# A change to a kernel

A Trainium2 kernel in raw Bass. Each change is traced through the code before it is run; then its result is given, and at the end why.

## The inputs

From the reference program:

~~~python
D_MODEL = 1024
BATCH = 1
SEQ = 256
DEPTH = 2
N_META = 16
BLK = 128
PAD = BLK - N_META
ROPE_THETA = 10000.0
EPS = 1e-6
NEG = -1e30
FOX_HEADS = 8
FOX_DH = 64
MLA_HEADS = 8
MLA_NOPE = 64
MLA_ROPE = 32
MLA_V = 64
MLA_QLORA = 384
MLA_KVLORA = 256
SWA_HEADS = 8
SWA_KV_HEADS = 2
SWA_DH = 64
WINDOW = 128
BRANCH_W = 512
N_BRANCH = 3
SPLIT_SIZES = (
    FOX_HEADS * FOX_DH, FOX_HEADS * FOX_DH, FOX_HEADS * FOX_DH, FOX_HEADS, BRANCH_W,
    MLA_QLORA, MLA_KVLORA, MLA_ROPE, BRANCH_W,
    SWA_HEADS * SWA_DH, SWA_KV_HEADS * SWA_DH, SWA_KV_HEADS * SWA_DH, BRANCH_W,
    N_BRANCH * D_MODEL,
)
N_IN = sum(SPLIT_SIZES)
MIX_W = D_MODEL // 4
N_BRANCH_2 = 4
CHUNK = 64
ROPE_BASE = 10000.0
CONV_K = 4
RET_HEADS = 4
RET_DK = MIX_W // RET_HEADS
RET_DV = MIX_W // RET_HEADS
SSD_HEADS = 4
SSD_P = MIX_W // SSD_HEADS
SSD_N = 128
SSD_GROUPS = 2
SSD_CONV_CH = MIX_W + 2 * SSD_GROUPS * SSD_N
GLA_HEADS = 4
GLA_DK = MIX_W // (2 * GLA_HEADS)
GLA_DV = MIX_W // GLA_HEADS
def setup_inputs(seed=0):
    out = dict(first_inputs(seed))
    for name, value in second_inputs(seed + 1).items():
        if name != "x":
            out[name + "_2"] = value
    return out
def setup_inputs(seed=0):
    import zlib
    import numpy as np
    out = dict(_drawn_inputs(seed))
    spreads = {}
    factors = {'norm_g': 3.106,
     'g_cq': 8.0,
     'g_ckv': 6.299,
     'sinks': 5.607,
     'ret_norm_g_2': 20.437,
     'ssd_conv_b_2': 3.099,
     'ssd_norm_g_2': 11.948,
     'gla_b_alpha_2': 3.5,
     'gla_norm_g_2': 21.0,
     'ml_conv_b_2': 7.532,
     'ml_b_i_2': 64.0,
     'ml_norm_g_2': 22.315,
     'final_norm_g_2': 7.742,
     'ffn_norm_g_2': 6.651}
    for name, (base, spread) in spreads.items():
        noise = np.random.default_rng([zlib.crc32(name.encode()), seed]).standard_normal(out[name].shape)
        drawn = base * np.exp(spread * noise) if base else spread * noise
        out[name] = jnp.asarray(drawn.astype(out[name].dtype))
    for name, factor in factors.items():
        out[name] = (out[name] * factor).astype(out[name].dtype)
    return out
~~~

## The kernel

This version passes the check below. Parts that the changes do not touch are left out, as marked.

~~~python
from contextlib import ExitStack
import numpy as np
import concourse.bass as bass
from concourse import mybir
F32 = mybir.dt.float32
F32R = mybir.dt.float32r
U32 = mybir.dt.uint32
ALU = mybir.AluOpType
ACT = mybir.ActivationFunctionType
AX = mybir.AxisListType
P = 128
D = 1024
# ... lines 13 to 21 left out
NSLOT = 4
NHIGH = 2
# ... lines 24 to 27 left out
FF = 2816
EXPERTS = 8
NF = FF // P
# ... lines 31 to 38 left out
def constants():
    f = np.float32
    cols, parts = {}, []
    def put(name, a):
        full = np.zeros((P, a.shape[1]), f)
        full[:a.shape[0]] = a
        at = sum(x.shape[1] for x in parts)
        cols[name] = (at, a.shape[1])
        parts.append(full)
# ... lines 48 to 64 left out
    shared = sum(x.shape[1] for x in parts)
# ... lines 66 to 75 left out
    first = sum(x.shape[1] for x in parts)
# ... lines 77 to 86 left out
    for s in LV:
        levels.append(((i[:, None] // (2 * s) == i[None, :] // (2 * s)) & (i[:, None] // s % 2 == 0)
# ... lines 89 to 91 left out
def build(nc, a, consts, out, events):
    ccols, _, c_shared, c_first = constants()
    with ExitStack() as ctx:
# ... lines 95 to 101 left out
        first_block = max(c_first - c_shared + 36 * TA, 6144 + NF * SEQ)
        at_tail = -(-(at_ring + first_block + sum(n for _, n in ccols.values()) - c_first + 620) // 8) * 8
        with nc.sbuf_tensor("below_ring", [P, at_ring - n_low], F32):
            with nc.sbuf_tensor("memr_ring", [P, at_tail - at_ring], F32R) as memr_ring:
# ... lines 106 to 119 left out
        def carve(*shape):
            n = int(np.prod(shape))
            top[0] += n
            first = top[0] - n
            assert top[0] <= limit and (first >= n_low or top[0] <= n_low), (first, n, limit)
            if first < n_low:
                return shaped(mem_low[:, first:top[0]], shape)
            return shaped(mem_high[:, first - n_low:top[0] - n_low], shape)
        def carve_both(*shape):
            v = carve(*shape)
            lo = top[0] - int(np.prod(shape))
            if lo < n_low:
                return v, shaped(memr[:, lo:top[0]], shape)
            if lo >= at_tail:
                return shaped(mem_tail[:, lo - at_tail:top[0] - at_tail], shape), \
                    shaped(memr_tail[:, lo - at_tail:top[0] - at_tail], shape)
            return v, shaped(memr_ring[:, lo - at_ring:top[0] - at_ring], shape)
        def high_places(*shape):
            _, v = carve_both(*shape)
            return v.bitcast(F32), v
        wring, wring_r = zip(*[carve_both(SLOT) for _ in range(NSLOT)])
        hring, hring_r = zip(*[high_places(SLOT) for _ in range(NHIGH)])
        ring_end = top[0]
        at_h = top[0]
        h, hl = carve_both(KT, TA)
        at_hh = top[0]
        hf, hh = high_places(KT, TA)
# ... lines 147 to 155 left out
        asc = carve(4, TA)
# ... lines 157 to 166 left out
        gates, gates_r = carve_both(24, TA)
        zs, zs_r = carve_both(12, TA)
# ... lines 169 to 177 left out
        sm = [carve(432) for _ in range(2)]
        ptm = [carve(W2B) for _ in range(2)]
        ptx = [carve(TA) for _ in range(2)]
        assert top[0] <= at_sq + KT * TA
        late = asc.rearrange("p a b -> p (a b)")
# ... lines 183 to 185 left out
        T = SEQ
        c_all = sum(n for _, n in ccols.values())
        gates2, gates2_r = carve_both(32, T)
# ... lines 189 to 206 left out
        aw = [carve(W2B) for _ in range(2)]
        seg = [carve(W2B) for _ in range(2)]
# ... lines 209 to 213 left out
        roots = carve(7, T)
        top[0] = at_xbc
        lx = [carve(T) for _ in range(2)]
        lq = [carve(T) for _ in range(2)]
        lk = [carve(T) for _ in range(2)]
        o2 = sq[:, :, 0:T]
# ... lines 220 to 237 stand in the diff
        hi_f, hi_r = zip(*[high_places(2048) for _ in range(HI)])
        for _ in range(1):
            v, v_r = carve_both(2048)
            raw.append(v)
            raw_r.append(v_r)
        assert top[0] <= after_z
        top[0] = 0
        for _ in range(1):
            v, v_r = carve_both(2048)
            raw.append(v)
            raw_r.append(v_r)
        assert len(raw) == RAW
        he_f, he_h = zip(*[high_places(KT, CAP) for _ in range(2)])
        he_l = [high_places(KT, CAP)[1] for _ in range(2)]
        act_f, act_h = high_places(2, 2 * CAP)
        act_l = high_places(2, 2 * CAP)[1]
        act_e = carve(2, 2 * P)
        gt_r = high_places(T)[1]
        pall_f, pall_r = zip(*[high_places(2, CAP) for _ in range(2)])
        htok_f, htok_h = high_places(2, D)
        htok_l = high_places(2, D)[1]
# ... lines 259 to 261 left out
        ye_f, ye_h = high_places(D)
        ye_l = high_places(D)[1]
        assert top[0] <= n_low
        picked = asc.rearrange("p a b -> p (a b)")[:, 0:D]
# ... lines 266 to 269 left out
        SB = banks[2:4]
        TB = banks[4:6]
# ... lines 272 to 280 left out
        def sig(name, *key, by=1):
            s = family(name)
            counts[name] += by
            new[(name, *key)] = counts[name]
            value_of[0] = s, counts[name]
            return s, by
        def at(name, *key):
            return family(name), events.get((name, *key), 1)
# ... lines 289 to 324 left out
        def pput(name, n):
            pcol[name] = sum(k for _, k in pcol.values()), n
            assert sum(pcol[name]) <= par.shape[1], pcol[name]
# ... lines 328 to 330 left out
        def vecs(names, src, n):
# ... lines 332 to 334 left out
            param_dmas.append((par[:, c:c + n * len(names)].rearrange("p (r n) -> p r n", n=n),
                               src.rearrange("r (n p) -> p r n", p=P)))
        def smalls(name, src, n):
# ... lines 338 to 340 left out
            param_dmas.append((par[0:n, c:c + DEPTH], src.rearrange("l p -> p l")))
# ... lines 342 to 347 left out
        for l in range(DEPTH):
            pput(f"sinks{l}", 8)
            c = pcol[f"sinks{l}"][0]
            param_dmas.append((par[:, c:c + 8], a["sinks"][l:l + 1].broadcast_to((P, 8))))
# ... lines 352 to 370 left out
        for l in range(DEPTH):
            pput(f"d{l}", 2)
            c = pcol[f"d{l}"][0]
            for hd in range(4):
                param_dmas.append((par[64 * (hd % 2):64 * (hd % 2) + 64, c + hd // 2:c + hd // 2 + 1],
# ... lines 376 to 378 left out
            param_dmas.append((par[0:16, c:c + P], a["gla_w_alpha_2"][l]))
# ... lines 380 to 384 left out
        param_dmas.append((par[:, c:c + 64].rearrange("p (k c) -> p k c", k=KT),
# ... lines 386 to 391 left out
        rope_no = {name: i for i, (name, _) in enumerate(R)}
# ... lines 393 to 415 left out
        def pv2(pe, l, i):
# ... lines 417 to 426 left out
            for bank, lhs in ((OB, lambda t: vtok[:, m, t, 64 * hd:64 * hd + 64]), (XB, lambda t: const("ones")[:, 0:64])):
                if bank is OB or m == 3:
                    for t, c, i0 in ((0, 0, 0), (1, 256, P)):
                        ins = pe.matmul(bank[o0:o0 + 64, i0:T], lhs(t), w[:, c:c + T - i0],
                                        start=(t == 0), stop=(t == 1), skip_group_check=True)
            if hd % 2:
                if m == 3:
                    ins = pe.matmul(XB[:, 256:512], const("selpair", 4)[:, (hd // 2) * P:(hd // 2 + 1) * P],
                                    rowe[0:4, :], start=True, stop=True, skip_group_check=True)
# ... lines 436 to 449 left out
        YB = [*SB, *TB]
        UB = [(XB, OB), (ACC[0], ACC[1])]
        STEPS = [(2 * c, 2) for c in range(10)] + [(20, 1), (21, 1)]
        def up_parts(F, m):
            c, (f0, nf) = next((c, s_) for c, s_ in enumerate(STEPS) if s_[0] <= F < s_[0] + s_[1])
            raw = mring[c % 3][:, 2048 * m:2048 * m + KT * nf * P].rearrange("p (k c) -> p k c", k=KT)
            rest = (v[:, KT * P * m:KT * P * (m + 1)].rearrange("p (k c) -> p k c", k=KT)
# ... lines 457 to 474 stand in the diff
                    if F >= 2:
                        pe.wait_ge(*at("up_free", F - 2))
                    if F == 2:
                        pe.wait_ge(*at("raw_moved", 0))
                        pe.wait_ge(*at("raw_moved", 1))
                    if F == 1:
# ... lines 481 to 489 left out
                    for m, k, i in order:
                        if F == 0 and (m, k, i) == (0, 0, 1):
                            total(TB[1], ("ffn", l), sq[:, 0, :], T)
                        _, _, _, high, low = up_parts(F, m)
                        w_, h_, event = ((high, src[0], "h_high"), (high, src[1], "h_ready"), (low, src[0], None))[i]
# ... lines 495 to 498 left out
                        ins = pe.matmul(UB[F % 2][m][:, 0:T], w_[:, k, :], h_[:, k, 0:T],
# ... lines 500 to 505 left out
        def transposes(pe, g):
# ... lines 507 to 513 left out
            for qt, (q0, nq) in enumerate(TT):
# ... lines 515 to 523 left out
        def pv_pair(pe, g):
# ... lines 525 to 531 left out
            for t, nk, q0 in ((0, META, lo), (1, P, META), (2, P, META + P)):
                for i in range(2):
                    v, v0 = ((vf, 64 * (hd + i)), (vm, 64 * (hd + i)), (vw, 64 * (hd // 4)))[kind]
                    rhs = (ptx[(g + i) % 4][0:META, lo:], ptm[(g + i) % 4][:, 0:256], ptm[(g + i) % 4][:, 256:384])[t]
                    ins = pe.matmul(OB[64 * i:64 * i + 64, q0:TA], v[0:nk, t, v0:v0 + 64], rhs,
                                    start=(t == 0), stop=(t == 2), skip_group_check=True)
# ... lines 538 to 558 left out
        def gained(k):
            return (asc, tsc)[k // 4][:, k % 4, 0:T]
        token_root, token_scale = route[:, 17, 8:10], route[:, 17, 10:12]
        def moe_pe(pe, gemm, open_group):
# ... lines 563 to 576 left out
            for t in range(2):
                for c in range(2):
                    for k in range(4):
                        ins = pe.transpose(YB[2 * t + c][:, k * P:(k + 1) * P], gained(4 * c + k)[:, t * P:(t + 1) * P],
# ... lines 581 to 612 left out
            def up(p, g):
# ... lines 614 to 618 left out
                for half in range(2):
                    n = up_tile(g, half)
                    pe.wait_ge(family("m_split"), p * TILES + n + 1)
                    for k in range(4):
                        kk = 4 * half + k
                        for i, (h_, w_) in enumerate(((he_h, hi_r[n % HI]), (he_h, raw_r[n % RAW]), (he_l, hi_r[n % HI]))):
                            ins = pe.matmul(ACC[g % 2][0:CAP, :], h_[e % 2][:, kk, :], w_[:, 512 * k:512 * k + 512],
# ... lines 626 to 633 left out
            def down(p, d):
# ... lines 635 to 640 left out
                for f in range(2):
                    for half in range(2):
                        at_ = f * D + 512 * half
                        for i, (a_, w_) in enumerate(((act_h, hi_r[n % HI]), (act_h, raw_r[n % RAW]), (act_l, hi_r[n % HI]))):
                            ins = pe.matmul(SB[half][0:CAP, :], a_[:, d % 2, f * CAP:(f + 1) * CAP], w_[:, at_:at_ + 512],
# ... lines 646 to 684 left out
        def moe_sync(sp):
            def body(p):
                for g in range(UPS + 2):
                    parts = [(g, half) for half in range(2)] if g < UPS else []
                    for s_, j in parts + ([(g - 2, 2)] if g >= 2 else []):
                        n = up_tile(s_, j) if j < 2 else down_tile(s_)
                        sp.wait_ge(family("m_done"), p * TILES + n + 1)
                        sp.dma_start(raw[n % RAW], a["moe"][s_ // HALF, s_ % HALF, j]).then_inc(family(f"m_raw{n % RAW}"), 16)
            turns(sp, body)
        def moe_act(act):
            A, cp = nc.scalar.activation, nc.scalar.copy
            act.wait_ge(*at("token_sums", 0))
            A(token_root, XB[:, 0:2], ACT.Sqrt, bias=eps[:, 0:1], scale=1.0 / D).then_inc(*sig("token_root", 0))
# ... lines 698 to 705 left out
            def high(p, n):
                act.wait_ge(family(f"m_raw{n % RAW}"), p * (16 * TILES // RAW) + 16 * (n // RAW + 1))
                act.wait_ge(*tile_done(p, n - HI))
                cp(hi_r[n % HI], raw[n % RAW]).then_inc(family("m_high"), 1)
# ... lines 710 to 713 left out
            def picked_out(p, e):
                for j in range(2):
                    act.wait_ge(family("m_picked"), p * 2 * EXPERTS + 2 * e + j + 1)
                    cp(picked[0:CAP, 512 * j:512 * j + 512], (XB, OB)[j][0:CAP, :]).then_inc(family("m_picked_out"), 1)
# ... lines 718 to 722 left out
            def y_high(p, e):
                act.wait_ge(*tile_done(p, down_tile(HALF * e + HALF - 1)))
                for j in range(2):
                    cp(ye_h[0:CAP, 512 * j:512 * j + 512], SB[j][0:CAP, :]).then_inc(family("m_y_high"), 1)
            def body(p):
                for s in range(UPS + 2):
# ... lines 729 to 744 left out
                    if c == 0 and e:
                        act.wait_ge(family("m_gt_full"), p * EXPERTS + e)
                        cp(gt_r[0:CAP, :], XB[0:CAP, 0:T]).then_inc(family("m_gt"), 1)
# ... lines 748 to 751 left out
                    if s >= 2:
                        act.wait_ge(family("m_turned"), p * UPS + s - 1)
                        cp(act_h[:, s % 2, :], TB[s % 2][:, 0:2 * CAP]).then_inc(family("m_act_high"), 1)
# ... lines 755 to 758 left out
        def moe_dve(dve, st):
            V = nc.vector
            S3, TS, TTn = V.scalar_tensor_tensor, V.tensor_scalar, V.tensor_tensor
# ... lines 762 to 820 left out
            def low(p, n):
                dve.wait_ge(family("m_high"), p * TILES + n + 1)
                TTn(raw_r[n % RAW], raw[n % RAW], hi_f[n % HI], ALU.subtract).then_inc(family("m_split"), 1)
            def he_low(p, e, j):
# ... lines 825 to 827 left out
                TTn(he_l[e % 2][:, 4 * j:4 * j + 4, :], (XB, OB)[j][:, 0:4 * CAP].rearrange("p (k c) -> p k c", k=4),
                    he_f[e % 2][:, 4 * j:4 * j + 4, :], ALU.subtract).then_inc(family("m_he"), 1)
# ... lines 830 to 835 left out
            def y_low(p, e):
                for j in range(2):
                    part = slice(512 * j, 512 * j + 512)
                    dve.wait_ge(family("m_y_high"), p * 2 * EXPERTS + 2 * e + j + 1)
                    TTn(ye_l[0:CAP, part], SB[j][0:CAP, :], ye_f[0:CAP, part], ALU.subtract).then_inc(family("m_y_low"), 1)
# ... lines 841 to 890 left out
        def _(pe):
# ... lines 892 to 912 left out
            def split_pieces(src, kt, c, cuts):
# ... lines 914 to 917 left out
                high, low = hring_r[(len(splits) - 1) % NHIGH], wring_r[n % NSLOT]
                return n, first, *(v[:, 0:kt * c].rearrange("p (k c) -> p k c", k=kt) for v in (high, low))
            seen = [-1]
            def gemm3(name, ch, c0, m, operands, out, slots=tuple(range(KT)), key=None, src=(hh, hl)):
                n, first, high, low = ch
# ... lines 923 to 932 left out
                for k, i in order:
                    w_, h_, event = kinds[i]
# ... lines 935 to 945 left out
            def gemm3_two(names, ch, cols, m, lo, n, key, src=(hh, hl), between=None):
                first, high, low = ch[1:]
# ... lines 948 to 953 left out
                for part in ((0, 1), (2,)):
                    if part == (2,) and between:
                        between()
                    for name, bank, c0 in zip(names, two, cols):
                        for k in range(KT):
                            for i in part:
                                w_, h_, event = kinds[i]
# ... lines 961 to 993 left out
            for l in range(DEPTH):
# ... lines 995 to 1114 left out
                phase_end.append(len(tiles))
# ... lines 1116 to 1121 left out
            for l in range(DEPTH):
# ... lines 1123 to 1172 left out
                def gate_units(n):
                    for _ in range(n):
# ... lines 1175 to 1210 left out
                for k, (mat, feature_tiles) in enumerate(NORMS):
                    gemm(("ssm", l, k), [(const(mat), squ[:, t, :]) for t in feature_tiles], lambda b: b[:, 0:T])
                gate_units(3)
                for n in range(4):
                    ch = split_pieces(a["w_branch_2"][l, n], 2, D, (0, 512, D))
# ... lines 1216 to 1222 left out
                phase_end.append(len(tiles))
# ... lines 1224 to 1239 left out
            for c in range(2):
                pe.wait_ge(*at(("act_gained", "dve_gained")[c]))
                for t in range(2):
                    for k in range(4):
                        ins = pe.transpose(YB[2 * t + c][:, k * P:(k + 1) * P], h2[:, 4 * c + k, t * P:(t + 1) * P],
# ... lines 1245 to 1247 left out
        def _(sp):
            def ring_chunk(n):
                if n >= NSLOT:
                    sp.wait_ge(*at(*last_use[n - NSLOT]))
                for o, k, c, src in chunks[n]:
                    sp.dma_start(wring[n % NSLOT][:, o:o + k * c].rearrange("p (k c) -> p k c", k=k), src)\
                        .then_inc(*sig(f"w_loaded{n % NSLOT}", n, by=16))
# ... lines 1255 to 1261 stand in the diff
                                 w[0][:, lo:hi].rearrange("(k p) c -> p k c", p=P)).then_inc(*sig(f"mlp_w13_{c % 3}", c, by=16))
                sp.dma_start(mring[c % 3][:, 4096:4096 + nf * D].rearrange("p (k c) -> p k c", k=nf),
                             a["ffn_w2_2"][0][lo:hi, :].rearrange("(k p) c -> p k c", p=P))\
                    .then_inc(*sig(f"mlp_w2_{c % 3}", c, by=16))
            xs = gates.rearrange("p a b -> p (a b)")
            sp.dma_start(cs[:, 0:P], consts[:, 0:P]).then_inc(*sig("tables", by=16))
            sp.dma_start(xs[0:META, 0:D], a["meta_tokens"]).then_inc(*sig("x_loaded", 0, by=16))
            for t in range(2):
                sp.dma_start(xs[:, (t + 1) * D:(t + 2) * D], a["x"][0, t * P:(t + 1) * P, :])\
# ... lines 1271 to 1273 left out
            for n in range(mid):
                if n == 1:
                    sp.dma_start(cs[:, P:c_shared], consts[:, P:c_shared]).then_inc(*sig("tables_rest", by=16))
                if n == params2_from[0]:
                    sp.wait_ge(*at("o_full", 12 * DEPTH - 1))
                    sp.wait_ge(*at("y_ready", 12 * DEPTH - 1))
                ring_chunk(n)
                if n >= params2_from[0]:
                    for dst, src in later[:6]:
                        sp.dma_start(dst, src, allow_slow_non_contiguous=True)\
# ... lines 1284 to 1286 left out
            sp.wait_ge(*at("mix_done", 0))
            for c in range(12):
                if c == 2:
                    sp.wait_ge(*at("up1", 1))
                    for i in range(2):
                        sp.wait_ge(*at("raw_moved", i))
                mlp_step(c)
            sp.wait_ge(*at("up1", NF - 1))
            for n in range(mid, len(chunks)):
                ring_chunk(n)
            moe_sync(sp)
            for t in range(2):
                for c in range(2):
                    sp.wait_ge(*at(("act_scaled", "dve_scaled")[t], c))
                    sp.dma_start(out[0, t * P:(t + 1) * P, 512 * c:512 * c + 512], ytok[:, t, 512 * c:512 * c + 512])\
                        .then_inc(*sig("out_stored", by=16))
            sp.wait_ge(*at("out_stored"))
        @block.gpsimd
        def _(pool):
# ... lines 1306 to 1310 left out
            for i, n in ((2, 384), (3, 256)):
                pl(pool.memset(eps[:, i:i + 1], EPS * n / D))
# ... lines 1313 to 1340 left out
        def _(act):
            A, cp = nc.scalar.activation, nc.scalar.copy
            st = Steps(act, "act_own")
            for i, (dst, src) in enumerate(param_dmas[:n1]):
# ... lines 1345 to 1347 left out
            def freed_by(i):
                s_, _, _ = tiles[i]
                if s_ < NHIGH:
                    return -1
                (_, *form, first), (_, *form_old, old), after = splits[s_], splits[s_ - NHIGH], splits[s_ - NHIGH + 1][3]
                return min(old + i - first, after - 1) if form_old == form else after - 1
            def high_parts(until, done=None):
                while high_no[0] < until and (done is None or freed_by(high_no[0]) <= done):
# ... lines 1356 to 1363 left out
                    raw, high = (v[:, 0:kt * c].rearrange("p (k c) -> p k c", k=kt)[:, :, c0:c1]
                                 for v in (wring[n % NSLOT], hring_r[s_ % NHIGH]))
                    cp(high, raw).then_inc(*sig("w_high", i))
# ... lines 1367 to 1376 left out
            def high_tile(key, k, src, slot, n, lo=0):
                st.settle()
                cp(hh[:, slot, lo:n], src[:, lo:n]).then_inc(*sig("h_high", key, k))
            act.wait_ge(*at("memory_set"))
            def raw_and_square(key, raw, gain, src, k, n):
                if k == 0:
                    st(A(stat[0:1, 1, 14:15], eps[0:1, 0:1], ACT.Sqrt))
                if raw is not None:
                    st(A(raw[1][:, k, 0:n], src[:, k, 0:n], ACT.Identity, scale=pc(gain, k)), sig("h_high", key, k))
                st(A(sq[:, k, 0:n], src[:, k, 0:n], ACT.Square), sig("squares", key, k))
            def root_of_sum(bank, key, slot, n, least=0):
                act.wait_ge(*at("sum_full", bank is OB, key))
                st(A(rstd[:, slot, 0:n], bank[:, 0:n], ACT.Sqrt, bias=eps[:, least:least + 1], scale=1.0 / D),
# ... lines 1390 to 1393 left out
            for l in range(DEPTH):
                if l == 0:
                    act.wait_ge(*at("norm_gains", 0))
                for k in range(KT):
# ... lines 1398 to 1402 left out
                    raw_and_square(("raw", l), raw1, f"norm_g{l}", x, k, TA)
# ... lines 1404 to 1408 left out
                def high_some(tiles):
                    for k in tiles:
                        act.wait_ge(*at("h_raw", l, k))
                        cp(hh[:, k, :], h[:, k, :]).then_inc(*sig("h_high", l, k))
                if l:
                    root_of_sum(XB, ("raw", l), 0, TA)
                for j in range(5):
                    b = full(act, "cq", l, j)
                    lo = m0 if j < 3 else 0
                    st(cp(cqkv[:, j, lo:], b[:, lo:TA]))
                    st(A(qw[:, j, lo:], b[:, lo:TA], ACT.Square), free("cq", l, j))
                    ahead("cq", l, j)
                    if l == 0 and j == 2:
                        root_of_sum(XB, ("raw", l), 0, TA)
# ... lines 1423 to 1429 left out
                for nm, dst, lo in (("fq", qf, m0), ("fk", kf, 0)):
                    for j in range(4):
                        b = full(act, nm, l, j)
                        st(cp(dst[0:64, 2 * j, lo:], b[0:64, lo:TA]))
                        st(cp(dst[0:64, 2 * j + 1, lo:], b[64:128, lo:TA]), free(nm, l, j))
# ... lines 1435 to 1474 left out
                for t, (t0, nt) in enumerate(TT):
                    b = full(act, "wv", l, t)
                    st(cp(vw[0:nt, t, :], b[0:nt, 0:P]), free("wv", l, t))
# ... lines 1478 to 1482 left out
                for nm, dst, lo in (("mq", qm, m0), ("mk", km, 0)):
                    for j in range(4):
                        b = full(act, nm, l, j)
                        st(cp(dst[0:64, 2 * j, lo:], b[0:64, lo:TA]))
                        st(cp(dst[0:64, 2 * j + 1, lo:], b[64:128, lo:TA]), free(nm, l, j))
                        ahead(nm, l, j)
                for t, (t0, nt) in enumerate(TT):
                    b = full(act, "mv", l, t)
                    st(cp(vm[0:nt, t, :], b[0:nt, 0:512]), free("mv", l, t))
                ahead("mv", l, 2)
                def pt_copy(g):
                    act.wait_ge(*at("pt_full", g))
                    st(cp(ptm[g % 4][:, :], TB[g % 2][:, 0:W2B]), sig("pt_act", g))
                for i in range(24):
# ... lines 1497 to 1504 left out
                    for t, (t0, nt) in list(enumerate(TT))[m0 > 0:]:
# ... lines 1506 to 1515 left out
                def high_branch(n):
                    act.wait_ge(*at("y_ready", 12 * l + 4 * n + 3))
                    for k, slot in enumerate(branch_slots(n)):
# ... lines 1519 to 1554 left out
            for l in range(DEPTH):
# ... lines 1556 to 1561 left out
                def high_some(tiles):
                    for k in tiles:
                        act.wait_ge(*at("h_raw", ("mix", l), k))
                        cp(hh[:, k, 0:T], h[:, k, 0:T]).then_inc(*sig("h_high", ("mix", l), k))
                for j, name in enumerate((nm, l, i) for nm in ("rq", "rk") for i in range(2)):
                    copy_unit(asc[:, rope_tile(name), 0:T], name, slice(0, P))
# ... lines 1568 to 1597 left out
                def gate_tanh(n):
                    for _ in range(n):
# ... lines 1600 to 1606 left out
                for src, dst, n in ((tsc[0:36, 0, 0:T], 0, 36), (lg, 1, P)):
                    st(A(asc[0:n, dst, 0:T], src, ACT.Abs))
                    st.settle()
                    st(A(asc[0:n, dst, 0:T], asc[0:n, dst, 0:T], ACT.Exp, scale=-1.0))
                st(A(stat[0:4, 1, 15:16], pc(f"a_log{l}", parts=4), ACT.Exp))
                st.settle()
                for dst, n in ((0, 36), (1, P)):
                    st(A(asc[0:n, dst, 0:T], asc[0:n, dst, 0:T], ACT.Ln, bias=1.0), sig("ln2", l, dst))
                gate_tanh(GATES_BEFORE[0])
                for j in range(10):
# ... lines 1617 to 1619 left out
                    st(A(asc[:, 2 + j % 2, 0:T], conv[:, j, :], ACT.Tanh, scale=0.5), sig("conv_tanh", l, j))
# ... lines 1621 to 1636 left out
                st(A(squ, o2, ACT.Square), sig("o_squares", l))
                gate_tanh(2)
                for k in range(7):
                    name = ("ssm", l, k)
                    b = full(act, *name)
                    st(A(roots[:, k, :], b[:, 0:T], ACT.Ln, bias=eps[:, 0:1], scale=1.0 / (256 if k == 2 else 64)),
                       free(*name))
# ... lines 1644 to 1649 stand in the diff
                    else:
                        old = splits_before_ffn[0] + F - NHIGH
                        act.wait_ge(*at(*last_use[splits[old][0]]))
                    if F < NSLOT:
                        act.wait_ge(*at(*last_use[chunks_before_ffn[0] + F - NSLOT]))
                    c, raw, _, high, _ = up_parts(F, m)
                    act.wait_ge(*at(f"mlp_w13_{c % 3}", c))
                    st(cp(high, raw), sig("up_high", F, m))
# ... lines 1658 to 1684 left out
                if l == 0:
# ... lines 1686 to 1689 left out
                    st(cp(hh[:, :, 0:T], raw3[0]), sig("raw_moved", 0))
                    act.wait_ge(*at("h_ready", ("ffn", l), KT - 1))
                    st(cp(hl[:, :, 0:T], raw3_lf), sig("raw_moved", 1))
                    for F in range(NF):
                        act.wait_ge(*at("up_scaled", F))
                        st(A(tanh3[F % 2], hid[F % 2], ACT.Tanh, scale=0.5), sig("up_tanh", F))
# ... lines 1696 to 1701 stand in the diff
            act.wait_ge(*at("moe_added"))
            st(A(sq[:, 0:4, 0:T], x2[:, 0:4, :], ACT.Square), sig("act_squares"))
            for k in range(4):
                st(A(h2[:, k, :], x2[:, k, :], ACT.Identity, scale=pc("final_g2", k)), sig("act_gained") if k == 3 else None)
            act.wait_ge(*at("token_sums", 1))
            st(A(token_root, XB[:, 0:2], ACT.Sqrt, bias=eps[:, 0:1], scale=1.0 / D), sig("token_root", 1))
            act.wait_ge(*at("token_scale", 1))
            for c in range(2):
                act.wait_ge(*at("y_turned", 0, c))
                st(A(ytok[:, 0, 512 * c:512 * c + 512], YB[c][:, :], ACT.Identity, scale=token_scale[:, 0:1]),
                   sig("act_scaled", c))
        @block.vector
        def _(dve):
# ... lines 1715 to 1718 left out
            def raw_low(key, raw, gain, src, k, n):
                dve.wait_ge(*at("h_high", key, k))
                st(V.scalar_tensor_tensor(out=raw[2][:, k, 0:n], in0=src[:, k, 0:n], scalar=pc(gain, k),
                                          in1=raw[0][:, k, 0:n], op0=ALU.mult, op1=ALU.subtract), sig("h_ready", key, k))
# ... lines 1723 to 1743 left out
            for k in range(KT):
                raw_low(("raw", 0), raw1, "norm_g0", x, k, TA)
            def normalise(root, slot, gcol, src, dst, tiles, done, n=TA, d0=0, lo=0, then=None):
# ... lines 1747 to 1750 left out
                for i, k in enumerate(tiles):
# ... lines 1752 to 1757 left out
            def low_tile(key, k, src, slot, n, lo=0):
                dve.wait_ge(*at("h_high", key, k))
                st(V.tensor_tensor(hl[:, slot, lo:n], src[:, lo:n], hf[:, slot, lo:n], ALU.subtract), sig("h_ready", key, k))
            def low_h(key, k, n):
                dve.wait_ge(*at("h_high", key, k))
                st(V.tensor_tensor(hl[:, k, 0:n], h[:, k, 0:n], hf[:, k, 0:n], ALU.subtract), sig("h_ready", key, k))
            low_no = [0]
            def low_until(until):
                while low_no[0] < until:
# ... lines 1767 to 1769 left out
                    n, kt, c, _ = splits[s_]
                    dve.wait_ge(*at("w_high", i))
                    raw, high, low = (v[:, 0:kt * c].rearrange("p (k c) -> p k c", k=kt)[:, :, c0:c1]
                                      for v in (wring[n % NSLOT], hring[s_ % NHIGH], wring_r[n % NSLOT]))
                    st(V.tensor_tensor(low, raw, high, ALU.subtract), sig("w_split", i))
            def low_after(*name):
                low_until(cast_before.get(name, 0))
            def ready(*name):
                low_until(tile_of.get(name, -1) + 1)
                return full(dve, *name)
            def low_up(F, m):
# ... lines 1781 to 1786 stand in the diff
                lo = first_row(l)
                st(V.scalar_tensor_tensor(out=zs[:, j, lo:], in0=zs[:, j, lo:], scalar=1.0, in1=b[:, lo:TA],
                                          op0=ALU.add, op1=ALU.mult), free("z", l, j))
                low_after("z", l, j)
            low_until(AHEAD - 1)
            for k in range(KT):
                add_square(("raw", 0), k, TA)
            for l in range(DEPTH):
# ... lines 1795 to 1798 left out
                normalise(at("root_done", 0, ("raw", l)), 0, f"norm_g{l}", x, h, range(KT), lambda k: sig("h_raw", l, k))
# ... lines 1800 to 1815 left out
                st(V.tensor_tensor(asc[0:32, 3, :], b[0:32, 0:TA], rstd[0:32, 0, :], ALU.mult), free("kr", l))
# ... lines 1817 to 1831 left out
                st(V.tensor_tensor(tsc[0:8, 3, :], tsc[0:8, 2, :], asc[0:8, 2, :], ALU.subtract))
# ... lines 1833 to 1843 left out
                def rope(name, m, cos, sin, mat_src, outs, done, c0=m0):
# ... lines 1845 to 1849 left out
                    for i, (dst, lo, hi) in enumerate(outs):
# ... lines 1851 to 1854 left out
                rope(("krr", l), 32, const("cos32", 32), const("sin32", 32), asc[0:32, 3, :],
# ... lines 1856 to 1861 left out
                for i in range(5):
# ... lines 1863 to 1865 left out
                    st(V.tensor_tensor(low_rank[2][:, i, lo:], cqkv[:, i, lo:], low_rank[0][:, i, lo:], ALU.subtract),
                       sig("h_ready", name, i % 3))
                for j in range(4):
                    r = rope_no["wq", l, j]
                    low_after("wq", l, j)
                    rope(("rot", "wq", l, j), P, const("cos64"), const("sin64"), asc[:, r % 2, :],
# ... lines 1872 to 1875 left out
                rope(("rot", "wk", l), P, const("cos64"), const("sin64"), asc[:, r % 2, :],
# ... lines 1877 to 1881 left out
                for j in range(4):
                    low_after("mq", l, j)
                    if j < 2:
                        r = rope_no["mr", l, j]
                        rope(("rot", "mr", l, j), P, const("cos32"), const("sin32"), asc[:, r % 2, :],
# ... lines 1887 to 1899 left out
                for i in range(24):
# ... lines 1901 to 1911 left out
                    for t, (t0, nt) in list(enumerate(TT))[m0 > 0:]:
# ... lines 1913 to 1934 left out
                    for t, (t0, nt) in list(enumerate(TT))[m0 > 0:]:
# ... lines 1936 to 1943 left out
                def low_branch(n):
                    for k, slot in enumerate(branch_slots(n)):
# ... lines 1946 to 1989 left out
            S3, TS, TTn = V.scalar_tensor_tensor, V.tensor_scalar, V.tensor_tensor
# ... lines 1991 to 2055 left out
            for l in range(DEPTH):
# ... lines 2057 to 2127 left out
                st(TTn(rows[64:68, :], rowb[0:4, :], asc[0:4, 0, 0:T], ALU.add))
                st(TTn(tsc[32:36, 2, 0:T], rowb[32:36, :], asc[32:36, 0, 0:T], ALU.subtract))
                st(TTn(lx[1], lx[0], asc[:, 1, 0:T], ALU.subtract))
# ... lines 2131 to 2137 left out
                st(TTn(rows[32:36, :], tsc[32:36, 1, 0:T], rowb[32:36, :], ALU.subtract))
# ... lines 2139 to 2150 left out
                for t in range(2):
                    b = ready("sxt", l, t)
                    st(S3(out=vtok[:, 1, t, :].rearrange("p (h c) -> p h c", h=4),
# ... lines 2154 to 2158 left out
                for i in range(12):
# ... lines 2160 to 2163 left out
                    if m == 0:
                        for c, n in ((0, T), (256, P)):
                            st(S3(out=w[:, c:c + n], in0=SB[g % 2][:, c:c + n], scalar=64 ** -0.5,
                                  in1=const("decay")[:, hd * T:hd * T + n], op0=ALU.mult, op1=ALU.mult),
                               sig("a_ready", g) if c else None)
                    else:
                        col = 0 if m == 1 else 32
                        for t, (c, n) in enumerate(((0, T), (256, P))):
                            st(S3(out=seg[g % 2][:, c:c + n], in0=TB[g % 2][:, c:c + n],
# ... lines 2173 to 2175 left out
                        st(S3(out=w[:, :], in0=SB[g % 2][:, 0:W2B], scalar=0.25 if m == 1 else 0.25 * 64 ** -0.5,
                              in1=seg[g % 2][:, :], op0=ALU.mult, op1=ALU.mult), sig("a_ready", g))
                    if l == 0 and i >= 4:
# ... lines 2179 to 2183 left out
                        st(S3(out=x2[:, k, :], in0=x2[:, k, :], scalar=pc("final_g", k), in1=rstd[:, 1, 0:T],
# ... lines 2185 to 2189 left out
                def level(n):
# ... lines 2191 to 2202 left out
                    st(TTn(x4[:, :, 1, :], g4[:, :, 1, :], mid, ALU.subtract))
                    st(TTn(x4[:, :, 0, :], mid, g4[:, :, 0, :], ALU.subtract), sig("level_arg", l, n))
# ... lines 2205 to 2233 left out
                for m, (nm, k0) in enumerate((("ret", 0), ("ssd", 2), ("gla", 3), ("ml", 5))):
                    for p in range(2):
# ... lines 2236 to 2239 left out
                        st(S3(out=dst, in0=o2[:, j, :], scalar=pc(f"{nm}_g{l}", p), in1=roots[:, k, :], op0=ALU.mult,
                              op1=ALU.mult), sig("y2_ready", l, m) if m == 1 and p else None)
                        if m != 1:
                            st.settle()
                            st(S3(out=zs2[:, j, :], in0=zs2[:, j, :], scalar=1.0 if m == 3 else 0.0, in1=dst,
# ... lines 2245 to 2251 left out
                for n in range(4):
                    for j in range(KT):
# ... lines 2254 to 2258 left out
                        st(S3(out=dst, in0=gates2[:, n * 8 + j, :], scalar=1.0, in1=b[:, 0:T], op0=ALU.add,
# ... lines 2260 to 2270 left out
                for j in range(KT):
                    b = ready("wo2", l, j)
                    st(S3(out=x2[:, j, :], in0=b[:, 0:T], scalar=0.5, in1=x2[:, j, :], op0=ALU.mult, op1=ALU.add),
# ... lines 2274 to 2286 left out
                if l == 0:
# ... lines 2288 to 2292 left out
                    for F in range(NF):
                        u1, u3 = (b_[:, 0:T] for b_ in UB[F % 2])
                        dve.wait_ge(*at("up0", F))
                        st.settle()
                        st(TTn(hid[F % 2], u1, rstd[:, 0, 0:T], ALU.mult), sig("up_scaled", F))
                        dve.wait_ge(*at("up1", F))
                        st(S3(out=hid[2 + F % 2], in0=u3, scalar=0.5, in1=rstd[:, 0, 0:T], op0=ALU.mult, op1=ALU.mult),
# ... lines 2300 to 2313 stand in the diff
                           sig("mlp_added", 0, j))
                else:
                    moe_dve(dve, st)
            dve.wait_ge(*at("moe_added"))
            st(TTn(sq[:, 4:8, 0:T], x2[:, 4:8, :], x2[:, 4:8, :], ALU.mult), sig("dve_squares"))
            for k in range(4, KT):
                st(TS(h2[:, k, :], x2[:, k, :], pc("final_g2", k), None, ALU.mult),
# ... lines 2321 to 2324 left out
            for c in range(2):
                dve.wait_ge(*at("y_turned", 1, c))
                st(TS(ytok[:, 1, 512 * c:512 * c + 512], YB[2 + c][:, :], token_scale[:, 1:2], None, ALU.mult),
                   sig("dve_scaled", c))
        return new
def kernel(**inputs):
# ... lines 2331 to 2336 left out
    for m, w in enumerate((w1, w3)):
        v = w.reshape(EXPERTS, 2, 4, P, HALF, 2 * P).transpose(0, 4, 1, 3, 2, 5)
        moe[:, :, 0:2].reshape(EXPERTS, HALF, 2, P, 4, 2, 2 * P)[:, :, :, :, :, m] = v
    moe[:, :, 2] = w2.reshape(EXPERTS, HALF, 2, P, D).transpose(0, 1, 3, 2, 4).reshape(EXPERTS, HALF, P, 2 * D)
# ... lines 2341 to 2345 left out
    for _ in range(2):
# ... lines 2347 to 2349 left out
        out = nc.dram_tensor("out_y", (1, SEQ, D), F32, kind="ExternalOutput").ap()
# ... lines 2351 to 2353 left out
~~~

## The check

Each version is built for the chip and then run in the instruction-level simulator with its race detector on. The run must end, and the outputs must be finite and agree with the reference within bounds. A version can fail by a data race, a semaphore race, a deadlock, NaN or inf, wrong values, a read of memory that it has not written, or a refusal by the build. The simulator fills memory that was never written with NaN and refuses most reads of bytes that still belong to an earlier tile.

## Change 1, to the kernel above

~~~diff
--- before.py
+++ after.py
@@ -220,18 +220,22 @@
         ytok = sq.rearrange("p a b -> p (a b)")[:, 0:2 * D].rearrange("p (t d) -> p t d", t=2)
         x2, h2 = x[:, :, META:TA], h[:, :, 0:T]
         top[0] = mark
-        mring = [carve(6144)]
-        actb = carve(NF, T)
+        mring, mring_r = map(list, zip(carve_both(6144)))
+        act3_h, act3_l = (high_places(3, T) for _ in range(2))
+        w2_high = high_places(4, D)
         assert top[0] <= after_z
         top[0] = upper
-        mring.append(carve(6144))
+        for views, v in zip((mring, mring_r), carve_both(6144)):
+            views.append(v)
         raw3 = high_places(KT, T)
         raw3_lf, raw3_l = high_places(KT, T)
         raw3 += (raw3_l,)
         top[0] = upper + 6144
-        mring.append(carve(6144))
+        for views, v in zip((mring, mring_r), carve_both(6144)):
+            views.append(v)
         hid = [tsc[:, i, 0:T] for i in range(4)]
         tanh3 = [asc[:, i, 0:T] for i in range(2)]
+        act3 = [asc[:, 2 + i, 0:T] for i in range(2)]
         top[0] = upper
         raw, raw_r = map(list, zip(*[carve_both(2048) for _ in range(6)]))
         top[0] = mark
@@ -457,18 +461,23 @@
                     for v in (*(r_[(splits_before_ffn[0] + F) % NHIGH] for r_ in (hring, hring_r)),
                               wring_r[(chunks_before_ffn[0] + F) % NSLOT]))
             return c, raw[:, :, (F - f0) * P:(F - f0 + 1) * P], *rest
+        def down_parts(F):
+            c, f = next((c, F - f0) for c, (f0, nf) in enumerate(STEPS) if f0 <= F < f0 + nf)
+            return c, mring_r[c % 3][:, 4096 + f * D:4096 + (f + 1) * D]
         def mlp(pe, l, total):
             def down(c):
                 f0, nf = STEPS[c]
-                w = mring[c % 3][:, 4096:4096 + nf * D].rearrange("p (k c) -> p k c", k=nf)
-                pe.wait_ge(*at(f"mlp_w2_{c % 3}", c))
-                for f in range(nf):
-                    pe.wait_ge(*at("hidden", f0 + f))
+                for F in range(f0, f0 + nf):
+                    _, low = down_parts(F)
+                    high, a_h, a_l = w2_high[1][:, F % 4, :], act3_h[1][:, F % 3, :], act3_l[1][:, F % 3, :]
+                    pe.wait_ge(*at("w2_split", F))
+                    pe.wait_ge(*at("hidden", F))
                     for j in range(KT):
-                        ins = pe.matmul(YB[j // 2][:, (j % 2) * T:(j % 2 + 1) * T], w[:, f, j * P:(j + 1) * P],
-                                        actb[:, f0 + f, :], start=(f0 + f == 0 and j % 2 == 0),
-                                        stop=(f0 + f == NF - 1), skip_group_check=True)
-                ins.then_inc(*sig("mlp_down", c))
+                        for i, (w_, a_) in enumerate(((high, a_h), (low, a_h), (high, a_l))):
+                            ins = pe.matmul(YB[j // 2][:, (j % 2) * T:(j % 2 + 1) * T], w_[:, j * P:(j + 1) * P], a_,
+                                            start=(F == 0 and j % 2 == 0 and i == 0), stop=(F == NF - 1 and i == 2),
+                                            skip_group_check=True)
+                    ins.then_inc(*sig("down_done", F))
             for c, (f0, nf) in enumerate(STEPS):
                 for f in range(nf):
                     F = f0 + f
@@ -1255,7 +1264,7 @@
             def mlp_step(c):
                 f0, nf = STEPS[c]
                 if c >= 3:
-                    sp.wait_ge(*at("mlp_down", c - 3))
+                    sp.wait_ge(*at("down_done", sum(STEPS[c - 3]) - 1))
                 lo, hi = f0 * P, (f0 + nf) * P
                 for m, w in enumerate((a["ffn_w1_2"], a["ffn_w3_2"])):
                     sp.dma_start(mring[c % 3][:, 2048 * m:2048 * m + KT * nf * P].rearrange("p (k c) -> p k c", k=KT),
@@ -1644,6 +1653,17 @@
                 st.settle()
                 st(A(roots, roots, ACT.Exp, scale=-0.5), sig("roots_ready", l))
                 gate_tanh(3)
+                def down_high(F):
+                    if F >= 4:
+                        act.wait_ge(*at("down_done", F - 4))
+                    c, low = down_parts(F)
+                    act.wait_ge(*at(f"mlp_w2_{c % 3}", c))
+                    st(cp(w2_high[1][:, F % 4, :], low.bitcast(F32)), sig("w2_high", F))
+                def act_high(F):
+                    act.wait_ge(*at("act_done", F))
+                    if F >= 3:
+                        act.wait_ge(*at("down_done", F - 3))
+                    st(cp(act3_h[1][:, F % 3, :], act3[F % 2]), sig("act_high", F))
                 def up_high(F, m):
                     if F >= NHIGH:
                         act.wait_ge(*at("up1", F - NHIGH))
@@ -1696,6 +1716,8 @@
                         if F + NHIGH < NF:
                             up_high(F + NHIGH, 0)
                             up_high(F + NHIGH, 1)
+                        act_high(F)
+                        down_high(F)
                     act.wait_ge(*at("up1", NF - 1))
             moe_act(act)
             st(A(stat[0:1, 1, 14:15], eps[0:1, 0:1], ACT.Sqrt))
@@ -1781,6 +1803,10 @@
                 dve.wait_ge(*at("up_high", F, m))
                 _, raw, high, _, low = up_parts(F, m)
                 st(V.tensor_tensor(low, raw, high, ALU.subtract), sig("up_split", F, m))
+            def low_down(F):
+                dve.wait_ge(*at("w2_high", F))
+                _, low = down_parts(F)
+                st(V.tensor_tensor(low, low.bitcast(F32), w2_high[0][:, F % 4, :], ALU.subtract), sig("w2_split", F))
             def silu_tile(l, j):
                 b = ready("z", l, j)
                 dve.wait_ge(*at("z_tanh", l, j))
@@ -2300,14 +2326,17 @@
                            sig("up_free", F))
                         dve.wait_ge(*at("up_tanh", F))
                         st.settle()
-                        st(S3(out=actb[:, F, :], in0=tanh3[F % 2], scalar=1.0, in1=hid[F % 2], op0=ALU.add, op1=ALU.mult))
+                        st(S3(out=act3[F % 2], in0=tanh3[F % 2], scalar=1.0, in1=hid[F % 2], op0=ALU.add, op1=ALU.mult))
                         st.settle()
-                        st(TTn(actb[:, F, :], actb[:, F, :], hid[2 + F % 2], ALU.mult), sig("hidden", F))
+                        st(TTn(act3[F % 2], act3[F % 2], hid[2 + F % 2], ALU.mult), sig("act_done", F))
                         if F + NHIGH < NF:
                             low_up(F + NHIGH, 0)
                             low_up(F + NHIGH, 1)
+                        dve.wait_ge(*at("act_high", F))
+                        st(TTn(act3_l[1][:, F % 3, :], act3[F % 2], act3_h[0][:, F % 3, :], ALU.subtract), sig("hidden", F))
+                        low_down(F)
                     low_until(phase_end[2] + AHEAD)
-                    dve.wait_ge(*at("mlp_down", 11))
+                    dve.wait_ge(*at("down_done", NF - 1))
                     st(V.tensor_copy(stat[0:1, 0, 14:15], stat[0:1, 0, 13:14]), sig("ffn_done"))
                     for j in range(KT):
                         st(TTn(x2[:, j, :], YB[j // 2][:, (j % 2) * T:(j % 2 + 1) * T], x2[:, j, :], ALU.add),
~~~

### Trace

1. The hunks in order.
 - Layout: `mring` gains f32r twins `mring_r`. `actb` (22 x 256) gives way to `act3_h`, `act3_l` (3 x 256 each, both as f32/f32r pairs) and `w2_high` (4 x 1024). `act3` takes `asc[:, 2:4]`.
 - PE `down`: three f32r products per (F, j) into `YB` (banks of `SB`, `TB`); waits `w2_split` and `hidden`; increments `down_done` per F.
 - SP: the ring wait becomes `down_done` of the last tile of step c-3.
 - ACT: adds `down_high`, `act_high`, and their calls after `up_high(F + NHIGH, ...)`.
 - DVE: adds `low_down`, `act_done`, the low part of the activation, and the final wait on `down_done`.

2. Does the layout fit, and do the views line up? Before: 6144 + 22*256 = 11776 columns from `mark`. After: 6144 + 2*768 + 4096 = 11776. The sum is identical, so `assert top[0] <= after_z` and the `6144 + NF * SEQ` term still hold. `zip(carve_both(6144))` gives `(v,)` and `(v_r,)`, so both names become one-element lists. The append loop adds one view to each. `high_places` returns (F32, F32R), so `act3_h[1]` and `w2_high[1]` are f32r and `[0]` is F32. The ranges at `mark` and at `upper` already carry `high_places` or `carve_both` views (`hi_r`, and six `raw` of 2048 over the same 12288 columns as the last two rings). The exact positions of `at_ring` and `at_tail` are left out; nothing printed puts a seam inside a ring.

3. Are the operands legal? `w2_high[1]` and `act3_h[1]` are written by ACT copies with f32r output. The two lows are written by DVE subtracts with f32r output. The DMA-written bytes of w2 reach the PE only after `low_down` rewrites them, because `pe.wait_ge(*at("w2_split", F))` precedes the matmuls. Moving width is 256 and output is 1 KiB of a 2 KiB bank. All new ACT and DVE operands are in SBUF, in full partitions. `low_down` writes in place at equal addresses with two tensor inputs, which the Trainium skill's VectorE page keeps out of the 2-port modes that read and write different halves.

4. Do the PSUM flags survive three products? F=0, j=0, i=0 has start and clears the bank's bits; i=1,2 add to columns 0:256. j=1, i=0 has no start, finds clear bits in 256:512 and overwrites; i=1,2 add. For F=10 all add; F=21 stops at i=2 for both halves. This is the one-start-per-bank idiom that the Trainium skill's PSUM page allows for disjoint columns. A start on i=1 would have lost the first product, but `i == 0` is in the condition. `total(TB[1], ...)` uses one of these banks earlier; `hidden(0)` depends on `rstd` scaling in `up_scaled(0)`, so the down product follows that sum's use.

5. Tile indices: `down_parts(0)` is step 0, columns 4096:5120; F=1 is 5120:6144; F=11 is step 5, slot 2, second half; F=20 is step 10, slot 1, first half; F=21 is step 11, slot 2, first half. The DMA writes `4096 + nf * D` with k outermost, matching. SP at c=3 waits `sum((0, 2)) - 1` = 1; at c=11 it waits 16+2-1 = 17. Each is the last tile of its ring slot.

6. Can the DMA overwrite w2 while ACT or DVE still reads it? `down_done(1)` follows PE's wait for `w2_split(1)`, which follows `w2_high(1)`, which follows ACT's wait on `mlp_w2_0`. The same chain orders the next increment of `mlp_w2_0` after the old wait, so the DMA semaphore keeps one transfer in flight. Both w1/w3 uses finish before `up1(1)` and so before `hidden(1)`.

7. Activation buffers. `act3[F % 2]`: DVE writes it for F, settles, multiplies in place and signals `act_done`. ACT reads after that. DVE writes the same slot at F+2, but already in trip F it stood at `dve.wait_ge(*at("act_high", F))`, which closes the write after read. That wait also covers DVE's own read after its multiply, since ACT waited on `act_done` itself. This matters because the Trainium skill's VectorE page says the DRAIN does not make a same-engine read safe.
 `act3_h[F % 3]`: F=3 overwrites slot 0 after `down_done(0)`, and that follows `hidden(0)`, so both PE and DVE have read it. `act3_l` for F=3 follows `act_high(3)`, inheriting the order. `w2_high[F % 4]`: F=4 waits `down_done(0)`, after `w2_split(0)`. F=21 waits 18 and 17 in turn.

8. Does the deeper dependence deadlock? The lines that call `down` (500 to 505) are left out, so the exact place is not shown; try a lag of one step: up(0), up(1), up(2), up(3), down(0), up(4), up(5), down(1).
 F=0..2: `act_high` has no ring wait. In trip 1, ACT finishes `up_high(3)` and DVE `low_up(3)` before either needs `act_high(1)`, so up(3) can run. F=3: ACT waits `down_done(0)`; PE issues it after up(3), needing only `hidden(0)` and `w2_split(0)`, both from trip 0. `down_high(3)` has no wait. F=5: needs `down_done(2)` in down(1), placed after up(5), whose splits came in trip 3. F=12 needs 9, in down(4) after up(11): met. F=20 needs 17 (down(8), after up(19)); F=21 needs 18 (down(9), after up(20)). The tail needs `hidden(21)` only.

9. Would a lag of two steps hang instead? Then down(0) follows up(5), while trip 3's `act_high` wants `down_done(0)`. In trip 3 the splits for tile 5 are made before that wait, but up(4) and up(5) need `up_free(2)` and `up_free(3)`, both signalled earlier in their trips. PE passes up(5) and reaches down(0). However, step 2's weights need only SP's `up1(1)` and `raw_moved`, so nothing closes a ring there either. With no lag, down(0) precedes up(2), and trips 0 and 1 still supply `hidden` and `w2_split` without needing it.

10. Is ACT's first write into the old gates/z area safe? Previously DVE was the only writer of `actb`, which lay there. Now ACT writes `act3_h` and `w2_high`, but `act_high(0)` waits `act_done(0)`, which is late on DVE and itself follows PE's `up1(0)`; `down_high(0)` comes after on the same queue. Earlier DVE and PE readers are therefore past. For `asc[:, 2:4]`, DVE's first write follows `up_tanh(0)` and `up1(0)`, behind ACT's and PE's mixer use. Whether the `late` view of `asc` holds live data is on left-out lines, yet `conv_tanh` scratches those rows in the same layer.

11. Exit: `dve.wait_ge(*at("down_done", NF - 1))` precedes the reads of `YB`, replacing `mlp_down` 11. No printed wait on `mlp_down` remains. Net semaphore families grow by four; the total in use is not printed. Closures `down_parts`, `low_down` and `down_high` are all defined before their calls in the emitted order.

12. Weighing: no fault was found in addresses, flags, order or cycle. The riskiest new access is ACT's reuse of `act3_h[F % 3]` while PE may read it, closed by `act.wait_ge(*at("down_done", F - 3))`. The remaining doubt is in left-out lines: the placement of `down`, the semaphore total and the memory seams. Values should stay close to the reference, since only the low-by-low product is dropped. The forecast is a pass.

Verdict before the run: it passes the check (chance of passing: 84 in 100).

### Result

The version read memory that it had not written, or went out of bounds.

~~~text
RuntimeError: Attempt to read data for sbuf tensor memr_ring (id: 9) accessed memory that's potentially conflicting with
  - mem_high (line 112, 
~~~

## Trying a fix

The message, cut after `line 112, `, names a read through `memr_ring` of bytes that belong to `mem_high`. For a place inside the ring, `carve_both` returns a `mem_high` view and a `memr_ring` view over the same columns. SP's DMA writes w2 through `mring[c % 3]`, the first view. The changed `down_parts` returns only `mring_r`, so `cp(..., low.bitcast(F32))` in `down_high` reads the fresh bytes through the second; `bitcast` changes the dtype, not the tensor. `low_down` repeats the slip for its first input. The likely ring is `mring[0]`, though its position rests on left-out lines. The raw bytes must be read through the view that the DMA wrote, as `low_until` and the MoE `low` do. Returning both views from `down_parts` mends ACT and DVE for every ring; PE keeps `mring_r`, which DVE writes first.

~~~diff
--- before.py
+++ after.py
@@ -464,10 +464,10 @@
         def down_parts(F):
             c, f = next((c, F - f0) for c, (f0, nf) in enumerate(STEPS) if f0 <= F < f0 + nf)
-            return c, mring_r[c % 3][:, 4096 + f * D:4096 + (f + 1) * D]
+            return c, *(r_[c % 3][:, 4096 + f * D:4096 + (f + 1) * D] for r_ in (mring, mring_r))
         def mlp(pe, l, total):
             def down(c):
                 f0, nf = STEPS[c]
                 for F in range(f0, f0 + nf):
-                    _, low = down_parts(F)
+                    _, _, low = down_parts(F)
                     high, a_h, a_l = w2_high[1][:, F % 4, :], act3_h[1][:, F % 3, :], act3_l[1][:, F % 3, :]
                     pe.wait_ge(*at("w2_split", F))
@@ -1657,7 +1657,7 @@
                     if F >= 4:
                         act.wait_ge(*at("down_done", F - 4))
-                    c, low = down_parts(F)
+                    c, raw, _ = down_parts(F)
                     act.wait_ge(*at(f"mlp_w2_{c % 3}", c))
-                    st(cp(w2_high[1][:, F % 4, :], low.bitcast(F32)), sig("w2_high", F))
+                    st(cp(w2_high[1][:, F % 4, :], raw), sig("w2_high", F))
                 def act_high(F):
                     act.wait_ge(*at("act_done", F))
@@ -1806,6 +1806,6 @@
             def low_down(F):
                 dve.wait_ge(*at("w2_high", F))
-                _, low = down_parts(F)
-                st(V.tensor_tensor(low, low.bitcast(F32), w2_high[0][:, F % 4, :], ALU.subtract), sig("w2_split", F))
+                _, raw, low = down_parts(F)
+                st(V.tensor_tensor(low, raw, w2_high[0][:, F % 4, :], ALU.subtract), sig("w2_split", F))
             def silu_tile(l, j):
                 b = ready("z", l, j)
~~~

DMA, ACT copy and DVE's first input now use one view, and DVE's output and PE's read use the other, in that order. Addresses, space, waits and semaphore counts stay as they were; the in-place subtract through twin views already occurs in `low_until`. What remains is a second fault behind the first: a seam at `at_tail` inside a ring, the left-out calls of `down`, or live rows in `asc[:, 2:4]`. None is indicated by a printed line, so a pass is likely. Chance of passing: 82 in 100.

The patched version passed the check.

The pass confirms that reading w2 through `mring` removes the refusal; no run tested the ACT and DVE hunks apart, and the patched version was not run on a chip. The two reads keep their addresses, F32 dtype and waits, so the patch only quiets the check while the program does the same as before. It gives up no part of the change and no overlap.

## Why change 1 failed

The rule is the check's, which refuses most reads of bytes that still belong to an earlier tile, and the message shows it applied: these bytes must be read under the tensor that last wrote them, whatever other name covers the same columns. Before the change, w2 was both loaded and read by PE as `mring`, and `up_high` and `low_up` still take their raw weights from it.

A chip would likely see no harm: both names cover the same bytes, an F32 bitcast of F32R keeps them, and `mlp_w2_*` orders the load before the read (not run).

The trace in hindsight. Step 2 is where the trace first missed the fault. It judged sizes, list shapes, dtypes and seams, but not which tensor each view belongs to. Step 6 followed the DMA to ACT by semaphores alone, and step 3 checked output dtypes, the order before PE's read, the memory and the in-place overlap; neither asked under which tensor ACT reads `low.bitcast(F32)`.

A printed contrast was at hand: `cp(high, raw)` in `up_high` takes its input from `mring`, while `high_places` buffers take both names from one f32r tensor, so there a `bitcast` is enough. Step 12 then named the reuse of `act3_h` as the riskiest access, and the patched version passes with that reuse unchanged; its forecast of a pass was false.

The PSUM flags of step 4, the tile indices of step 5 and the wait chains of steps 6 and 7 hold on recount. Step 8 has two false sentences: `down_high(3)` does wait, on `mlp_w2_1`, and the tail needs `w2_split(21)` as well as `hidden(21)`. Neither wait closes a cycle under the placements of `down` that steps 8 and 9 try, and the real placement is on left-out lines.

To carry over. Where a change reads a buffer through a second tensor laid over the same bytes, follow each read to the tensor name that its last writer used. A `bitcast` of the alias does not change that name.
